# Tidying of the phase driver, helper signatures and helper names across the sync, scalar, vector and tensor programs

A Trainium2 kernel in raw Bass, reviewed for correctness before it was run.

## The reference

~~~python
import math
import jax, jax.numpy as jnp
from jax import lax
import numpy as np
D_MODEL = 2048
BATCH = 1
SEQ = 256
DEPTH = 1
MIX_WIDTH = D_MODEL
ATT_HEADS = 8
ATT_HEAD_DIM = (MIX_WIDTH // 2) // ATT_HEADS
ATT_WIDTH = ATT_HEADS * ATT_HEAD_DIM
DILATED_CONFIGS = ((128, 1), (512, 4), (2048, 16))
RET_HEADS = 8
RET_V_DIM = (MIX_WIDTH - ATT_WIDTH) // RET_HEADS
RET_K_DIM = RET_V_DIM // 2
RET_QK_WIDTH = RET_HEADS * RET_K_DIM
RET_WIDTH = RET_HEADS * RET_V_DIM
RET_CHUNK = 128
IN_WIDTHS = (ATT_WIDTH, ATT_WIDTH, ATT_WIDTH, RET_QK_WIDTH, RET_QK_WIDTH, RET_WIDTH, RET_WIDTH)
IN_WIDTH = sum(IN_WIDTHS)
IN_SPLITS = tuple(int(i) for i in np.cumsum(IN_WIDTHS)[:-1])
D_FF = ((8 * D_MODEL // 3 + 255) // 256) * 256
N_ADA = 9
EPS = 1e-6
kernel_name = 'hybrid_dilated_attn_retention_macaron_adaln'
def _rmsnorm(x, g):
    xf = x.astype(jnp.float32)
    y = xf * lax.rsqrt(jnp.mean(xf * xf, axis=-1, keepdims=True) + EPS)
    return (y * g.astype(jnp.float32)).astype(x.dtype)
def _modulate(h, shift, scale):
    return h * (1.0 + scale) + shift
def _swiglu(h, w_gate, w_up, w_down):
    return (jax.nn.silu(h @ w_gate) * (h @ w_up)) @ w_down
def _dilated_branch(q, k, v, window, dilation):
    b, s, h, dh = q.shape
    blk = window // dilation
    span = blk * dilation
    s_pad = -(-s // span) * span
    nb = s_pad // span
    pad = ((0, 0), (0, s_pad - s), (0, 0), (0, 0))
    def split(t):
        return jnp.pad(t, pad).reshape(b, nb, blk, dilation, h, dh)
    def with_prev(t):
        prev = jnp.pad(t, ((0, 0), (1, 0), (0, 0), (0, 0), (0, 0), (0, 0)))[:, :-1]
        return jnp.concatenate([prev, t], axis=2)
    qb = split(q)
    kk = with_prev(split(k))
    vv = with_prev(split(v))
    scores = jnp.einsum('bnqrhd,bnkrhd->bnrhqk', qb, kk).astype(jnp.float32) * (dh ** -0.5)
    qi = jnp.arange(blk)[:, None]
    kj = jnp.arange(2 * blk)[None, :]
    dist = qi + blk - kj
    band = (dist >= 0) & (dist <= blk)
    valid = band[None] & ((jnp.arange(nb)[:, None, None] > 0) | (kj >= blk)[None])
    scores = jnp.where(valid[:, None, None], scores, -jnp.inf)
    m = jnp.max(scores, axis=-1, keepdims=True)
    p = jnp.exp(scores - m)
    den = jnp.sum(p, axis=-1)
    o = jnp.einsum('bnrhqk,bnkrhd->bnqrhd', p, vv.astype(jnp.float32))
    o = o / jnp.transpose(den, (0, 1, 4, 2, 3))[..., None]
    lse = jnp.transpose(m[..., 0] + jnp.log(den), (0, 1, 4, 2, 3))
    o = o.reshape(b, s_pad, h, dh)[:, :s]
    lse = lse.reshape(b, s_pad, h)[:, :s]
    return o, lse
def _dilated_attention(q, k, v):
    outs, lses = [], []
    for window, dilation in DILATED_CONFIGS:
        o, lse = _dilated_branch(q, k, v, window, dilation)
        outs.append(o)
        lses.append(lse)
    w = jax.nn.softmax(jnp.stack(lses, axis=0), axis=0)
    return jnp.sum(w[..., None] * jnp.stack(outs, axis=0), axis=0)
def _rotate_every_two(t):
    t1 = t[..., ::2]
    t2 = t[..., 1::2]
    return jnp.stack([-t2, t1], axis=-1).reshape(t.shape)
def _retention(q, k, v, g):
    b, s, h, dk = q.shape
    dv = v.shape[-1]
    pos = jnp.arange(s, dtype=jnp.float32)
    angle = jnp.repeat(1.0 / (10000.0 ** jnp.linspace(0.0, 1.0, dk // 2, dtype=jnp.float32)), 2)
    theta = pos[:, None] * angle[None, :]
    cos = jnp.cos(theta)[None, :, None, :]
    sin = jnp.sin(theta)[None, :, None, :]
    q = q.astype(jnp.float32)
    k = k.astype(jnp.float32) * (dk ** -0.5)
    v = v.astype(jnp.float32)
    q = q * cos + _rotate_every_two(q) * sin
    k = k * cos + _rotate_every_two(k) * sin
    log_g = jnp.log(1.0 - 2.0 ** (-5.0 - jnp.arange(h, dtype=jnp.float32)))
    C = RET_CHUNK
    n = s // C
    qc = q.reshape(b, n, C, h, dk)
    kc = k.reshape(b, n, C, h, dk)
    vc = v.reshape(b, n, C, h, dv)
    idx = jnp.arange(C, dtype=jnp.float32)
    diff = idx[:, None] - idx[None, :]
    decay = jnp.where(diff[None] >= 0, jnp.exp(jnp.maximum(diff, 0.0)[None] * log_g[:, None, None]), 0.0)
    intra = jnp.einsum('bnihd,bnjhd->bnhij', qc, kc) * decay[None, None]
    intra = jnp.einsum('bnhij,bnjhe->bnihe', intra, vc)
    zeta = jnp.exp((C - 1.0 - idx)[None, :] * log_g[:, None])
    kv = jnp.einsum('bnjhd,bnjhe,hj->nbhde', kc, vc, zeta)
    g_chunk = jnp.exp(C * log_g)[None, :, None, None]
    def step(state, kv_c):
        return g_chunk * state + kv_c, state
    _, r_prev = lax.scan(step, jnp.zeros((b, h, dk, dv), jnp.float32), kv)
    xi = jnp.exp((idx + 1.0)[:, None] * log_g[None, :])
    cross = jnp.einsum('bnihd,nbhde->bnihe', qc, r_prev) * xi[None, None, :, :, None]
    o = (intra + cross).reshape(b, s, h, dv)
    mu = jnp.mean(o, axis=-1, keepdims=True)
    var = jnp.mean(jnp.square(o - mu), axis=-1, keepdims=True)
    o = ((o - mu) * lax.rsqrt(var + EPS)).reshape(b, s, h * dv)
    return o * jax.nn.silu(g.astype(jnp.float32))
def _token_mix(h, w_in, w_out):
    b, s, _ = h.shape
    proj = h @ w_in
    aq, ak, av, rq, rk, rv, rg = jnp.split(proj, IN_SPLITS, axis=-1)
    att = _dilated_attention(aq.reshape(b, s, ATT_HEADS, ATT_HEAD_DIM),
                             ak.reshape(b, s, ATT_HEADS, ATT_HEAD_DIM),
                             av.reshape(b, s, ATT_HEADS, ATT_HEAD_DIM)).reshape(b, s, ATT_WIDTH)
    ret = _retention(rq.reshape(b, s, RET_HEADS, RET_K_DIM),
                     rk.reshape(b, s, RET_HEADS, RET_K_DIM),
                     rv.reshape(b, s, RET_HEADS, RET_V_DIM), rg)
    y = jnp.concatenate([att, ret], axis=-1).astype(h.dtype)
    return y @ w_out
def setup_inputs(seed: int = 0) -> dict:
    key = jax.random.key(seed)
    ks = jax.random.split(key, 16)
    D = D_MODEL
    f32 = jnp.float32
    def nrm(k, shape, scale):
        return jax.random.normal(k, shape, f32) * scale
    def gain(k):
        return 1.0 + 0.01 * jax.random.normal(k, (DEPTH, D), f32)
    return {
        'x': jax.random.normal(ks[0], (BATCH, SEQ, D), f32),
        'c': jax.random.normal(ks[1], (BATCH, D), f32),
        'w_ada': nrm(ks[2], (DEPTH, D, N_ADA * D), 0.5 * D ** -0.5),
        'b_ada': nrm(ks[3], (DEPTH, N_ADA * D), 0.01),
        'g_ffn1': gain(ks[4]),
        'w1_gate': nrm(ks[5], (DEPTH, D, D_FF), D ** -0.5),
        'w1_up': nrm(ks[6], (DEPTH, D, D_FF), D ** -0.5),
        'w1_down': nrm(ks[7], (DEPTH, D_FF, D), D_FF ** -0.5),
        'g_mix': gain(ks[8]),
        'w_in': nrm(ks[9], (DEPTH, D, IN_WIDTH), D ** -0.5),
        'w_out': nrm(ks[10], (DEPTH, MIX_WIDTH, D), MIX_WIDTH ** -0.5),
        'g_ffn2': gain(ks[11]),
        'w2_gate': nrm(ks[12], (DEPTH, D, D_FF), D ** -0.5),
        'w2_up': nrm(ks[13], (DEPTH, D, D_FF), D ** -0.5),
        'w2_down': nrm(ks[14], (DEPTH, D_FF, D), D_FF ** -0.5),
        'g_final': 1.0 + 0.01 * jax.random.normal(ks[15], (D,), f32),
    }
def reference(x, c, w_ada, b_ada, g_ffn1, w1_gate, w1_up, w1_down, g_mix, w_in, w_out,
              g_ffn2, w2_gate, w2_up, w2_down, g_final):
    b = x.shape[0]
    for l in range(DEPTH):
        ada = (jax.nn.silu(c) @ w_ada[l] + b_ada[l]).reshape(b, N_ADA, 1, D_MODEL)
        sh1, sc1, gt1, sh2, sc2, gt2, sh3, sc3, gt3 = [ada[:, i] for i in range(N_ADA)]
        h = _modulate(_rmsnorm(x, g_ffn1[l]), sh1, sc1)
        x = x + 0.5 * gt1 * _swiglu(h, w1_gate[l], w1_up[l], w1_down[l])
        h = _modulate(_rmsnorm(x, g_mix[l]), sh2, sc2)
        x = x + gt2 * _token_mix(h, w_in[l], w_out[l])
        h = _modulate(_rmsnorm(x, g_ffn2[l]), sh3, sc3)
        x = x + 0.5 * gt3 * _swiglu(h, w2_gate[l], w2_up[l], w2_down[l])
    return _rmsnorm(x, g_final)
_drawn_inputs = setup_inputs
def setup_inputs(seed=0):
    import zlib
    import numpy as np
    out = dict(_drawn_inputs(seed))
    spreads = {}
    factors = {'b_ada': 5.944, 'g_ffn1': 8.0, 'g_mix': 8.0, 'g_ffn2': 8.0, 'g_final': 5.49}
    for name, (base, spread) in spreads.items():
        noise = np.random.default_rng([zlib.crc32(name.encode()), seed]).standard_normal(out[name].shape)
        drawn = base * np.exp(spread * noise) if base else spread * noise
        out[name] = __import__('jax').numpy.asarray(drawn.astype(out[name].dtype))
    for name, factor in factors.items():
        out[name] = (out[name] * factor).astype(out[name].dtype)
    return out
~~~

## The kernel before

This version passed the check below.

Parts that the change does not touch are left out, as marked.

~~~python
from contextlib import ExitStack
import numpy as np
import concourse.bass as bass
import concourse.mybir as mybir
F32 = mybir.dt.float32
F32R = mybir.dt.float32r
ALU = mybir.AluOpType
ACT = mybir.ActivationFunctionType
AX = mybir.AxisListType
P = 128
T = 256
D = 2048
DT = D // P
FF = 5632
GW = 512
NT = GW // P
KC = 2
CH = KC * GW
RING = 4
SETS = 2
HEADS = 8
DH = 128
DK = 64
MIX_IN = 6144
EPS = 1e-6
ATT_SCALE = DH ** -0.5
RET_SCALE = DK ** -0.5
NEG = -1.0e30
FA = 6
FB = FF // GW - FA
ADA_CHUNKS = DT // KC
ADA_STEPS = DT
EARLY_RING = 12
ACC = 2
ADA_REST = 2
HEADS_ADA = (27, 30, 43)
ROTATE_AT = (11, 12, 14, 15, 17, 18, 20, 21)
RET_CHUNK = 26
AQ, AK, AV, RQ, RK, RV, RG = 0, 8, 16, 24, 28, 32, 40
class Phase:
    def __init__(self, kind, bodies, kt, ada=0, norm=None, tile0=0, squares=None, heads=False):
        self.kind, self.bodies, self.ada, self.norm = kind, bodies, ada, norm
        self.tile0, self.squares, self.heads = tile0, squares, heads
# ... lines 44 to 46 left out
UP, DOWN, IN, OUT = "up", "down", "in", "out"
PHASES = [
# ... lines 49 to 62 left out
GATE_AFTER = {1: (0, 0.5), 6: (1, 1.0), 8: (2, 0.5)}
QUARTERS = DT // NT
ADA_FIRST = 2 * QUARTERS
ADA_ORDER = [q + QUARTERS * v for q in range(QUARTERS) for v in range(2)] + list(range(ADA_FIRST, 9 * D // GW))
# ... lines 67 to 80 left out
HEADS_AT = next(i for i, p in enumerate(PHASES) if p.heads)
def head_schedule():
    table = {}
    def put(chunk, *stages):
        table.setdefault(chunk, []).extend(stages)
    for h in range(HEADS):
# ... lines 87 to 113 left out
SCHEDULE = head_schedule()
TABLE = [("ident", P), ("ones_mean", P), ("eps", 2), ("rotate", P), ("cos", T), ("sin", T),
# ... lines 116 to 135 left out
EARLY = sum(n for _, n in TABLE[:3])
def build(nc, x_in_t, c_in_t, w_ada, b_ada_t, gains_t, w_all, table_t, out_t):
    with ExitStack() as ctx:
        def sb(name, shape, dt=F32):
            return ctx.enter_context(nc.sbuf_tensor(name, shape, dt))
        def sem(name):
            return ctx.enter_context(nc.semaphore(name))
# ... lines 143 to 170 left out
        HID_BYTES = FA * NT * 2 * T * 4
# ... lines 172 to 179 left out
        ps = ctx.enter_context(nc.psum_tensor("banks", [P, 8, 512], F32))
# ... lines 181 to 244 left out
        MISC = 4
        def group_out(g):
            return ps[:, 2 * g:2 * g + 2, :].rearrange("p b (n t) -> p (b n) t", t=T)
        def ahead_range(i, peeled):
            return range(PHASES[i].chunks - (RING if peeled else 0))
        def ahead(i, it, j):
            p = PHASES[i]
            return (it * p.chunks + (CHUNK0[i] + RING + j),
                    it * (p.chunks // RING) + (CHUNK0[i] + RING + j) // RING)
        def turned_o(h):
            return ps[:, 7 if h < 4 else 4 + (h - 4) // 2, h % 2 * T:h % 2 * T + T]
        def y_split(k):
            hi, lo = (AQ + k, AK + k) if k < HEADS else (RV + k - HEADS, RG + k - HEADS)
            return proj_r[:, hi, :], proj_r[:, lo, :]
        def row_bank(n):
            return 5 if n % 2 == 0 else 7
        def scaled(j):
            return (s2, s3)[j // 2 % 2][:, 2 * (j % 2):2 * (j % 2) + 2, :]
        def group_end(i, it, g):
            p = PHASES[i]
            return it * p.chunks + (RING + CHUNK0[i] + (g + 1) * p.group_chunks)
        def spread(total, j, n):
            return range(total * j // n, total * (j + 1) // n)
        def att_buf(s, h):
            flat = s[:, :, :].rearrange("p a t -> p (a t)")
            return flat[:, (h % 2) * 512:(h % 2) * 512 + 3 * P]
        def run_phases(eng, body, stage, after):
            for i, p in enumerate(PHASES):
                last = i == len(PHASES) - 1
                if p.heads:
                    def follow(chunk):
                        for name, n in SCHEDULE.get(chunk, ()):
                            if name in stage:
                                stage[name](n)
                    for it in range(p.bodies):
                        body(i, p, it, False, follow)
                    follow(p.chunks * p.bodies)
                elif i > 0:
                    with eng.Fori(0, p.bodies - 1 if last else p.bodies) as it:
                        body(i, p, it, False, None)
                    if last:
                        body(i, p, p.bodies - 1, True, None)
                after(i, p)
        def ada_part(p, it, j, total):
            if p.heads:
                j, n = it * p.chunks + j, HEADS_ADA[-1] - 1
            else:
                n = p.chunks - ADA_REST
            return spread(p.ada * total, j, n) if j < n else ()
        @block.sync
        def _(sp):
            def ada_chunk(group, k):
                sp.wait_ge(ada_step, group * ADA_STEPS + 2 * (k + 1))
                sp.dma_start(araw[:, k % RING, :], w_ada[bass.ds(group * ADA_CHUNKS + k, 1), :, :]
                             .rearrange("a p n -> (a p) n")).then_inc(ada_in[k % RING], 16)
            def w_chunk(number, slot):
                sp.wait_ge(lo_ready, number + 1)
                sp.dma_start(raw[:, slot, :], w_all[bass.ds(number, 1), :, :]
                             .rearrange("a p n -> (a p) n")).then_inc(raw_in[slot], 16)
            sp.dma_start(cc[:, 0, :], c_in_t).then_inc(const_in, 16)
            sp.dma_start(ada[:, :], b_ada_t).then_inc(const_in, 16)
            sp.dma_start(gain[:, :, :], gains_t).then_inc(const_in, 16)
            sp.dma_start(tab[:, 0:EARLY], table_t[:, 0:EARLY]).then_inc(const_in, 16)
            for q in range(QUARTERS):
                for n in range(2 * q, 2 * q + 2):
                    for k in range(ADA_CHUNKS):
                        number = ADA_CHUNKS * n + k
                        slot, before = number % EARLY_RING, number - EARLY_RING
                        if before >= 0 and k % 2 == 0:
                            sp.wait_ge(ada_step, 2 * RING + 2 * (before + 2))
                        elif before >= 0:
                            sp.wait_ge(ada_used, before // 2 + 1)
                        sp.dma_start(ada_early[:, slot, :], w_ada[number]).then_inc(early_in[slot], 16)
                        if n == 0 and k == RING - 1:
                            sp.dma_start(xs[:, :, :], x_in_t).then_inc(x_loaded, 16)
                        if (n, k) == ((1, ADA_CHUNKS - 1) if q == 0 else (2 * q, RING - 1)):
                            for c in range(4 * q, 4 * q + 4):
                                w_chunk(c, c % RING)
            for c in range(PHASES[0].chunks, PHASES[0].chunks + RING):
                w_chunk(c, c % RING)
            sp.dma_start(tab[:, EARLY:], table_t[:, EARLY:]).then_inc(table_in, 16)
            def body(i, p, it, peeled, follow):
                for j in ahead_range(i, peeled):
                    w_chunk(ahead(i, it, j)[0], j % RING)
                    for s in ada_part(p, it, j, ADA_CHUNKS):
                        ada_chunk((0 if p.heads else it * p.ada) + (ADA0[i] + s // ADA_CHUNKS), s % ADA_CHUNKS)
            run_phases(sp, body, {}, lambda i, p: None)
            for q in range(4):
                sp.wait_ge(out_ready, q + 1)
                sp.dma_start(out_t[:, 4 * q:4 * q + 4, :], xs[:, 4 * q:4 * q + 4, :]).then_inc(out_stored, 16)
            sp.wait_ge(out_stored, 64)
        @block.scalar
        def _(act):
            def w_hi(number, uses, slot):
                act.wait_ge(raw_in[slot], uses * 16 + 16)
                act.wait_ge(w_free, number + 1)
                nc.scalar.copy(whi[:, slot, :], raw[:, slot, :]).then_inc(hi_ready, 1)
            def square(n, q, tile, step):
                if n > 0:
                    act.wait_ge(part_ready, step)
                nc.scalar.activation(s2[:, :, :], xs[:, bass.ds(tile, NT), :], ACT.Square).then_inc(sq_ready, 1)
            def take_root(n):
                act.wait_ge(mean_ready, n + 1)
                nc.scalar.activation(root[:, :], ps[:, MISC, 0:T], ACT.Sqrt, bias=eps[:, 0:1]).then_inc(root_ready, 1)
            def modulate(n, pairs):
                for j in pairs:
                    act.wait_ge(xn_ready, 8 * n + j + 1)
                    for t in range(2):
                        k = 2 * j + t
                        ins = nc.scalar.activation(xsp[:, k, 0:T], scaled(j)[:, t, :], ACT.Identity,
                                                   bias=ada[:, 3 * n * DT + k:3 * n * DT + k + 1])
                    ins.then_inc(mod_hi, 1)
            def keep_v(m):
# ... lines 358 to 378 left out
                c = slice(HEADS * half, HEADS * half + HEADS)
                nc.scalar.activation(var[:, 2, c], var[:, 1, c], ACT.Sqrt).then_inc(std_ready, 1)
            def silu(half):
                act.wait_ge(in_kept, SETS + IN0[HEADS_AT + 1] - 1 + half)
                g = proj[:, RG + 4 * half:RG + 4 * half + 4, :]
                nc.scalar.activation(g, g, ACT.Silu).then_inc(g_silu, 1)
            def ret_hi(h):
                act.wait_ge(y_ret, h + 1)
                nc.scalar.copy(y_split(HEADS + h)[0], proj[:, RG + h, :]).then_inc(y_hi, 1)
            act.wait_ge(const_in, 64)
            nc.scalar.activation(cc[:, 1, :], cc[:, 0, :], ACT.Silu).then_inc(c_ready, 1)
            act.wait_ge(x_loaded, 16)
            for q in range(QUARTERS):
                if q > 0:
                    act.wait_ge(part_ready, q)
                square(0, q, NT * q, q)
            take_root(0)
            modulate(0, range(2))
            for c in range(4):
                w_hi(c, c // RING, c % RING)
            for q in range(1, QUARTERS):
                for c in range(4 * q, 4 * q + 4):
                    w_hi(c, c // RING, c % RING)
                modulate(0, range(2 * q, 2 * q + 2))
            def take_gate(done):
                act.wait_ge(w_free, done)
                nc.scalar.activation(s1[:, :, :], group_out(0), ACT.Silu).then_inc(silu_ready, 1)
            def hid_hi_part(i, p, it):
                act.wait_ge(hid_f32, it + (HID0[i] + 2))
                nc.scalar.copy(hid[:, bass.ds(it * NT + p.tile0, NT), 0:T], s3[:, :, :]).then_inc(hid_hi, 1)
            for c in range(PHASES[0].chunks, PHASES[0].chunks + RING):
                if c == PHASES[0].chunks + 2:
                    take_gate(RING + PHASES[0].chunks - 2)
                w_hi(c, c // RING, c % RING)
            hid_hi_part(0, PHASES[0], 0)
            def body(i, p, it, peeled, follow):
                def res_squares(g):
                    act.wait_ge(res_step, it * 2 + (SETS + RES0[i] + g + 1))
                    square(p.squares, None, it * 2 * NT + g * NT, it * 2 + (QUARTERS * p.squares + g))
                for j in ahead_range(i, peeled):
                    if p.kind == UP and j == p.group_chunks:
                        take_gate(group_end(i, it, 0))
                    if p.squares is not None and j == p.group_chunks + 1:
                        res_squares(0)
                    number, uses = ahead(i, it, j)
                    w_hi(number, uses, j % RING)
                    if follow:
                        follow(it * p.chunks + j)
                if p.kind == UP:
                    hid_hi_part(i, p, it)
                if p.squares is not None:
                    res_squares(1)
            def after(i, p):
                if p.squares is not None:
                    take_root(p.squares)
                    if p.squares < 3:
                        modulate(p.squares, range(DT // 2))
            run_phases(act, body, {"turn_v": keep_v, "exp": exp, "turn_p": keep_p, "attend": att_hi,
                                   "ret_out": keep_o, "std": std, "silu": silu, "split_ret": ret_hi}, after)
        @block.vector
        def _(dve):
            steps = [0]
            def then(ins):
                steps[0] += 1
                ins.then_inc(dve_step, 1)
                dve.wait_ge(dve_step, steps[0])
            def w_lo(number, slot):
                dve.wait_ge(hi_ready, number + 1)
                nc.vector.tensor_tensor(wlo[:, slot, :], raw[:, slot, :], whi[:, slot, :].bitcast(F32),
                                        ALU.subtract).then_inc(lo_ready, 1)
            def ada_mac(group, k, slot):
                chunk = k // KC
                src = araw[:, chunk % RING, (k % KC) * GW:(k % KC) * GW + GW]
                dst = acc[:, bass.ds(slot, 1), :].rearrange("p a n -> p (a n)")
                if k % KC == 0:
                    dve.wait_ge(ada_in[chunk % RING],
                                group * (16 * ADA_CHUNKS // RING)
                                + (chunk // RING + 1 - ADA_FIRST * ADA_CHUNKS // RING) * 16)
                if k == 0:
                    nc.vector.tensor_scalar(dst, src, cc[:, 1, 0:1], None, ALU.mult).then_inc(ada_step, 1)
                else:
                    dve.wait_ge(ada_step, group * ADA_STEPS + (2 * RING + k))
                    nc.vector.scalar_tensor_tensor(out=dst, in0=src, scalar=cc[:, 1, k:k + 1], in1=dst,
                                                   op0=ALU.mult, op1=ALU.add).then_inc(ada_step, 1)
            def ada_half(n, chunk):
                number = ADA_CHUNKS * n + chunk
                dve.wait_ge(early_in[number % EARLY_RING], 16 * (number // EARLY_RING + 1))
                for k in range(KC * chunk, KC * chunk + KC):
                    src, dst = ada_early[:, number % EARLY_RING, (k % KC) * GW:(k % KC) * GW + GW], acc[:, n % 2, :]
                    if k == 0:
                        ins = nc.vector.tensor_scalar(dst, src, cc[:, 1, 0:1], None, ALU.mult)
                    else:
                        dve.wait_ge(ada_step, 2 * RING + n * ADA_STEPS + KC * chunk + 2 * (k % KC))
                        ins = nc.vector.scalar_tensor_tensor(out=dst, in0=src, scalar=cc[:, 1, k:k + 1], in1=dst,
                                                             op0=ALU.mult, op1=ALU.add)
                    ins.then_inc(ada_step, 2)
            def ada_merge(n):
                dve.wait_ge(ada_used, ADA_CHUNKS // 2 * (n + 1))
                dve.wait_ge(ada_step, 2 * RING + (n + 1) * ADA_STEPS)
                nc.vector.tensor_tensor(acc[0:1, n % 2, :], ps[0:1, row_bank(n), :], acc[0:1, n % 2, :],
                                        ALU.add).then_inc(ada_merged, 1)
            def ada_keep(rnd, dst, n):
                dve.wait_ge(ada_turned, rnd + 1)
                nc.vector.tensor_reduce(asum[:, 0:n * NT], ps[:, 6:6 + n, :].rearrange("p b (n q) -> p (b n) q", q=P),
                                        AX.X, ALU.add).then_inc(asum_ready, 1)
                dve.wait_ge(asum_ready, rnd + 1)
                nc.vector.tensor_tensor(dst, asum_like(dst, n), dst, ALU.add).then_inc(ada_out, 1)
            def asum_like(dst, n):
                return asum[:, 0:n * NT] if len(dst.shape) == 2 else asum[:, 0:n * NT].rearrange(
                    "p (b n) -> p b n", b=n)
            def set_gate(layer, factor):
                c = slice((3 * layer + 2) * DT, (3 * layer + 3) * DT)
                then(nc.vector.tensor_scalar(gate[:, :], ada[:, c], factor, None, ALU.mult))
            def sum_squares(dst_q, step):
                dve.wait_ge(sq_ready, step + 1)
                nc.vector.tensor_reduce(s0[:, bass.ds(dst_q, 1), :].rearrange("p a t -> p (a t)"),
                                        s2[:, :, :].rearrange("p a t -> p t a"), AX.X, ALU.add).then_inc(part_ready, 1)
            def inverse_root(n):
                dve.wait_ge(root_ready, n + 1)
                then(nc.vector.reciprocal(rms[:, :], root[:, :]))
            def mod_scale(n, tiles, rounds):
                dve.wait_ge(ada_out, rounds)
                a = (3 * n + 1) * DT
                nc.vector.scalar_tensor_tensor(out=scl[:, tiles], in0=ada[:, a + tiles.start:a + tiles.stop], scalar=1.0,
                                               in1=gain[:, n, tiles], op0=ALU.add, op1=ALU.mult).then_inc(scl_ready, 1)
            def modulate(n, pairs):
                def lo(j):
                    dve.wait_ge(mod_hi, 8 * n + j + 1)
                    for t in range(2):
                        k = 2 * j + t
                        ins = nc.vector.scalar_tensor_tensor(
                            out=xsp[:, k, T:2 * T], in0=scaled(j)[:, t, :],
                            scalar=ada[:, 3 * n * DT + k:3 * n * DT + k + 1],
                            in1=xsp[:, k, 0:T].bitcast(F32), op0=ALU.add, op1=ALU.subtract)
                    ins.then_inc(mod_ready, 1)
                dve.wait_ge(scl_ready, pairs[0] // 2 + 1 if n == 0 else QUARTERS + n)
                for j in pairs:
                    if j >= 4:
# ... lines 517 to 526 left out
            def take_group(i, p, it, g):
                if p.kind == UP and g == 0:
                    return
                dve.wait_ge(w_free, group_end(i, it, g))
                r = group_out(g)
                if p.kind == UP:
                    dve.wait_ge(silu_ready, it + (HID0[i] + 2))
                    nc.vector.tensor_tensor(s3[:, :, :], s1[:, :, :], r, ALU.mult).then_inc(hid_f32, 1)
                elif p.kind == IN:
                    nc.vector.tensor_copy(proj[:, bass.ds(it * 2 * NT + (p.tile0 + g * NT), NT), :], r).then_inc(in_kept, 1)
                else:
                    for n in range(NT):
                        tile = it * 2 * NT + (g * NT + n)
                        x = xs[:, bass.ds(tile, 1), :].rearrange("p a t -> p (a t)")
                        ins = nc.vector.scalar_tensor_tensor(out=x, in0=r[:, n, :], scalar=gate[:, bass.ds(tile, 1)],
                                                             in1=x, op0=ALU.mult, op1=ALU.add)
                    ins.then_inc(res_step, 1)
            def hid_lo(i, p, it):
# ... lines 545 to 548 left out
            def mask_scores(h):
# ... lines 550 to 553 left out
                nc.vector.scalar_tensor_tensor(out=e, in0=ps[:, 4, 0:3 * P], scalar=ATT_SCALE, in1=mask,
                                               op0=ALU.mult, op1=ALU.add).then_inc(sc_masked, 1)
                dve.wait_ge(sc_masked, h + 1)
                nc.vector.tensor_reduce(mx[:, h % 2, 0:1], e[:, 0:P], AX.X, ALU.max)
                then(nc.vector.tensor_reduce(mx[:, h % 2, 1:2], e[:, P:3 * P], AX.X, ALU.max))
                nc.vector.tensor_scalar(nmx[:, h % 2, :], mx[:, h % 2, :], -1.0, None, ALU.mult).then_inc(max_ready, 1)
            def probs(h):
                dve.wait_ge(exp_ready, h + 1)
# ... lines 562 to 571 left out
            def rotated(j):
# ... lines 573 to 577 left out
                then(nc.vector.tensor_tensor(s3[:, 1, :], ps[:, 6, 0:T], sin, ALU.mult))
                nc.vector.tensor_tensor(x, s3[:, 0, :], s3[:, 1, :], ALU.add).then_inc(rot_kept, 1)
            def decayed(h):
                dve.wait_ge(ra_done, h + 1)
# ... lines 582 to 602 left out
            def gated(h):
# ... lines 604 to 606 left out
                nc.vector.tensor_tensor(g, turned_o(h), g, ALU.mult).then_inc(y_ret, 1)
            def heads_ada(n):
                group = ADA0[HEADS_AT] + n
                ada_keep(ROUND0[HEADS_AT] + n, ada[:, group * NT:(group + 1) * NT], 1)
# ... lines 611 to 649 left out
            hid_lo(0, PHASES[0], 0)
            def body(i, p, it, peeled, follow):
                def res_squares(g):
                    sum_squares(it * 2 + g, it * 2 + (QUARTERS * p.squares + g))
# ... lines 654 to 675 left out
                if p.ada and not p.heads:
                    ada_keep(it + ROUND0[i], ada[:, bass.ds(it * (p.ada * NT) + ADA0[i] * NT, p.ada * NT)], p.ada)
            def after(i, p):
                if i in GATE_AFTER:
                    dve.wait_ge(ada_out, ROUND0[i + 1])
                    set_gate(*GATE_AFTER[i])
                if p.squares is not None:
# ... lines 683 to 696 left out
        def _(pe):
            def halves(x):
                return lambda k: (x[:, k, 0:T], x[:, k, T:2 * T])
            def group_chunk(slot, x, k0, bank, last_k):
# ... lines 701 to 709 left out
                return ins
            def ada_turn(rnd, total, n, first=0):
                pe.wait_ge(ada_step, total * ADA_STEPS + 2 * RING)
                if rnd is not None:
                    pe.wait_ge(ada_out, rnd)
                for m in range(n):
                    for t in range(NT):
                        ins = nc.tensor.transpose(ps[:, 6 + m, t * P:t * P + P], acc[:, first + m, t * P:t * P + P], ident)
                ins.then_inc(ada_turned, 1)
            def mean(n):
                for q in range(QUARTERS):
                    pe.wait_ge(part_ready, QUARTERS * n + q + 1)
                    ins = nc.tensor.matmul(ps[:, MISC, 0:T], ones_mean, s0[:, q, :], start=(q == 0),
                                           stop=(q == QUARTERS - 1))
                ins.then_inc(mean_ready, 1)
            def turn_v(m):
                if m >= HEADS:
                    pe.wait_ge(in_kept, SETS + IN0[HEADS_AT] + 3 + (m - HEADS) // 4)
# ... lines 728 to 732 left out
                ins.then_inc(v_turned, 1)
            def scores(h):
                if h == 0:
                    pe.wait_ge(table_in, 16)
# ... lines 737 to 740 left out
                nc.tensor.matmul(ps[:, 4, 0:P], q[:, 0:P], k[:, 0:P], start=True, stop=True)
                nc.tensor.matmul(ps[:, 4, P:3 * P], q[:, P:T], k, start=True, stop=True).then_inc(sc_done, 1)
            def turn_p(h):
                pe.wait_ge(p_ready, h + 1)
                if h >= 1:
# ... lines 746 to 749 left out
                ins.then_inc(pt_done, 1)
            def attend(h):
                pe.wait_ge(pt_kept, h + 1)
                pe.wait_ge(v_kept, h + 1)
                if h >= 1:
                    pe.wait_ge(y_ready, h)
                rotated = sum(chunk < 3 * h + 4 for chunk in ROTATE_AT)
                if rotated:
                    pe.wait_ge(rot_kept, rotated)
                pt, v = att_buf(s1, h), proj[:, AV + h, :]
                nc.tensor.matmul(ps[:, 6, 0:T], v[:, 0:P], pt[:, 0:T], start=True, stop=False, skip_group_check=True)
                nc.tensor.matmul(ps[:, 6, P:T], v[:, P:T], pt[:, T:T + P], start=False, stop=True,
                                 skip_group_check=True).then_inc(ao_done, 1)
            def rotate_tile(j):
                pe.wait_ge(in_kept, SETS + IN0[HEADS_AT] + j // 4 + 1)
                pe.wait_ge(y_ready, sum(3 * h + 4 <= ROTATE_AT[j] for h in range(HEADS)))
                if j >= 1:
                    pe.wait_ge(rot_kept, j)
                nc.tensor.matmul(ps[:, 6, 0:T], rotate, proj[:, RQ + j, :], start=True, stop=True).then_inc(rot_done, 1)
            def ret_scores(h):
                if h == 0:
                    pe.wait_ge(rot_kept, HEADS)
# ... lines 772 to 775 left out
                q, k = proj[rows, RQ + h // 2, :], proj[rows, RK + h // 2, :]
                nc.tensor.matmul(ps[:, 4, 0:T], k[:, 0:P], q, start=True, stop=True)
                nc.tensor.matmul(ps[:, 4, T:T + P], k[:, P:T], q[:, P:T], start=True, stop=True).then_inc(ra_done, 1)
            def ret_out(h):
                pe.wait_ge(ra_kept, h + 1)
                pe.wait_ge(v_kept, HEADS + h + 1)
# ... lines 782 to 785 left out
                a, v = att_buf(s2, h), proj[:, RV + h, :]
                nc.tensor.matmul(ps[:, 5, 0:P], a[:, 0:P], v[:, 0:P], start=True, stop=True)
                nc.tensor.matmul(ps[:, 5, P:T], a[:, P:T], v[:, 0:P], start=True, stop=False)
                nc.tensor.matmul(ps[:, 5, P:T], a[:, T:T + P], v[:, P:T], start=False, stop=True).then_inc(ro_done, 1)
            def turn_o(h):
                pe.wait_ge(ro_norm, h + 1)
                if h < 2:
                    pe.wait_ge(v_kept, 2 * HEADS)
                elif h < 4:
                    pe.wait_ge(y_ret, 2)
                else:
                    pe.wait_ge(ra_kept if h < 6 else ro_kept, HEADS)
                for t in range(2):
                    ins = nc.tensor.transpose(turned_o(h)[:, t * P:t * P + P], proj[:, RV + h, t * P:t * P + P], ident)
                ins.then_inc(rt_done, 1)
            def heads_ada(n):
                pe.wait_ge(y_ready, HEADS)
                pe.wait_ge(rot_kept, HEADS)
                ada_turn(ROUND0[HEADS_AT] + n, ADA0[HEADS_AT] + n + 1, 1, n % ACC)
            def ada_half(n, chunk):
                if chunk == 1 and n >= 2:
                    pe.wait_ge(ada_merged, n - 1)
                    pe.wait_ge(ada_out, n // 2)
                number = ADA_CHUNKS * n + chunk
                pe.wait_ge(early_in[number % EARLY_RING], 16 * (number // EARLY_RING + 1))
                for k in range(KC):
                    ins = nc.tensor.matmul(ps[0:1, row_bank(n), :], cc[:, 1, KC * chunk + k:KC * chunk + k + 1],
                                           ada_early[:, number % EARLY_RING, k * GW:k * GW + GW], start=(chunk == 1 and k == 0),
                                           stop=(chunk == ADA_CHUNKS - 1 and k == KC - 1))
                ins.then_inc(ada_used, 1)
            def first_pair(c):
                g, k0 = c % 4 // 2, NT * (c // 4) + KC * (c % 2)
                pe.wait_ge(lo_ready, RING + c + 1)
                pe.wait_ge(mod_ready, k0 // 2 + 1)
                group_chunk(c % RING, halves(xsp), k0, 2 * g, DT - 1).then_inc(w_free, 1)
            pe.wait_ge(const_in, 64)
            pe.wait_ge(c_ready, 1)
            for q in range(QUARTERS):
                for n in range(2 * q, 2 * q + 2):
                    for k in range(1, ADA_CHUNKS, 2):
                        ada_half(n, k)
                        if q > 0 and n == 2 * q:
                            for c in {3: (0, 1, 2), 5: (3,)}.get(k, ()):
                                first_pair(4 * (q - 1) + c)
                if q == 0:
                    mean(0)
                pe.wait_ge(ada_merged, 2 * q + 2)
                ada_turn(q if q else None, 2 * q + 2, 2)
            for c in range(4 * QUARTERS - 4, 4 * QUARTERS):
                first_pair(c)
            def set_out(i, bodies, g):
                if PHASES[i].kind == UP:
                    pe.wait_ge(hid_f32 if g else silu_ready, bodies + (HID0[i] + 1))
                elif PHASES[i].kind == IN:
                    pe.wait_ge(in_kept, bodies * 2 + (SETS - 1 + g + IN0[i]))
                else:
                    pe.wait_ge(res_step, bodies * 2 + (SETS - 1 + g + RES0[i]))
            def body(i, p, it, peeled, follow):
                x = y_split if p.kind == OUT else halves(hid if p.kind == DOWN else xsp)
                for g in range(2):
                    if i > 0:
                        set_out(i - 1, PHASES[i - 1].bodies, g)
                    set_out(i, it, g)
                    for j in range(p.group_chunks):
                        c = g * p.group_chunks + j
                        pe.wait_ge(lo_ready, it * p.chunks + (RING + CHUNK0[i] + c + 1))
                        if p.norm is not None and g == 0:
                            pe.wait_ge(mod_ready, 8 * p.norm + j + 1)
                        if p.kind == OUT and g == 0:
                            pe.wait_ge(y_ready, KC * (j + 1))
                        if p.kind == DOWN and g == 0 and j in (0, p.group_chunks - 2):
                            pe.wait_ge(hid_ready, HID0[i] - (j == 0))
                        group_chunk(c % RING, x, KC * j, 2 * g, KC * p.group_chunks - 1).then_inc(w_free, 1)
                        if follow:
                            follow(it * p.chunks + c)
                if p.ada and not p.heads:
                    ada_turn(it + ROUND0[i], it * p.ada + (ADA0[i] + p.ada), p.ada)
            def after(i, p):
                if p.squares is not None:
                    mean(p.squares)
            def run():
                for i, p in enumerate(PHASES):
                    if p.heads:
                        def follow(chunk):
                            for name, n in SCHEDULE.get(chunk, ()):
                                if name in stage:
                                    stage[name](n)
                        for it in range(p.bodies):
                            body(i, p, it, False, follow)
                        follow(p.chunks * p.bodies)
                    elif i > 0:
                        with pe.Fori(0, p.bodies) as it:
                            body(i, p, it, False, None)
                    after(i, p)
            stage = {"turn_v": turn_v, "scores": scores, "turn_p": turn_p, "attend": attend, "rotate": rotate_tile,
                     "ret_scores": ret_scores, "ret_out": ret_out, "turn_o": turn_o, "ada": heads_ada}
            run()
def chunks(w):
    k, n = w.shape
    return w.reshape(k // (KC * P), KC, P, n // GW, GW).transpose(3, 0, 2, 1, 4).reshape(n // GW, k // (KC * P), P, CH)
def columns(v):
    return np.ascontiguousarray(v.reshape(-1, P).T)
def weights_in_order(w1_gate, w1_up, w1_down, w_in, w_out, w2_gate, w2_up, w2_down):
    total = sum(p.chunks * p.bodies for p in PHASES)
    flat = np.empty((total, P, CH), np.float32)
    at = 0
    def put(part):
        nonlocal at
        part = part.reshape(-1, P, CH)
        flat[at:at + len(part)] = part
        at += len(part)
    def swiglu(gate, up, down):
        gate, up, down = chunks(gate), chunks(up), chunks(down)
        cut = FA * NT // KC
        for first, last in ((0, FA), (FA, FA + FB)):
            for g in range(first, last):
                both = np.stack([gate[g], up[g]])
                if at == 0:
                    both = both.reshape(2, QUARTERS, 2, P, CH).transpose(1, 0, 2, 3, 4)
                put(both)
            put(down[:, :cut] if first == 0 else down[:, cut:])
    swiglu(w1_gate, w1_up, w1_down)
    put(chunks(w_in))
    put(chunks(w_out))
    swiglu(w2_gate, w2_up, w2_down)
    return flat
def kernel(x, c, w_ada, b_ada, g_ffn1, w1_gate, w1_up, w1_down, g_mix, w_in, w_out,
           g_ffn2, w2_gate, w2_up, w2_down, g_final):
    import concourse.bacc as _bacc
    from concourse.bass_utils import run_bass_kernel_spmd as _run
    nc = _bacc.Bacc("TRN2", target_bir_lowering=False, num_devices=1)
    arrays = {
        "x_t": np.ascontiguousarray(x[0].T.reshape(DT, P, T).transpose(1, 0, 2)),
        "c_t": columns(c[0]),
        "w_ada_chunks": chunks(w_ada[0])[ADA_ORDER].reshape(-1, P, CH),
        "b_ada_t": columns(b_ada[0]),
        "gains_t": np.stack([columns(g_ffn1[0]), columns(g_mix[0]), columns(g_ffn2[0]), columns(g_final)], 1),
# ... lines 923 to 926 left out
    args = [nc.dram_tensor(name, a.shape, F32, kind="ExternalInput").ap() for name, a in arrays.items()]
    out = nc.dram_tensor("out_t", (P, DT, T), F32, kind="ExternalOutput").ap()
    build(nc, *args, out)
    r = _run(nc, [arrays], core_ids=[0])
    got = r.results[0]["out_t"]
    return np.ascontiguousarray(got.transpose(1, 0, 2).reshape(D, T).T)[None]
~~~

## The change

The tensor engine carried its own copy of the loop over phases. It now shares `run_phases` with the other engines, and a `peel` flag tells the driver not to split off the last trip. An unused argument of `square` goes, the small `asum_like` helper is folded into `ada_keep`, `first_pair` takes the name `first_chunk` because it handles one chunk, and a literal 4 becomes `QUARTERS`. The instruction stream of every engine is meant to stay as it was.

~~~diff
--- before.py
+++ after.py
@@ -267,11 +267,11 @@
             return range(total * j // n, total * (j + 1) // n)
         def att_buf(s, h):
             flat = s[:, :, :].rearrange("p a t -> p (a t)")
             return flat[:, (h % 2) * 512:(h % 2) * 512 + 3 * P]
-        def run_phases(eng, body, stage, after):
+        def run_phases(eng, body, stage, after, peel=True):
             for i, p in enumerate(PHASES):
-                last = i == len(PHASES) - 1
+                last = peel and i == len(PHASES) - 1
                 if p.heads:
                     def follow(chunk):
                         for name, n in SCHEDULE.get(chunk, ()):
                             if name in stage:
@@ -328,9 +328,9 @@
                     w_chunk(ahead(i, it, j)[0], j % RING)
                     for s in ada_part(p, it, j, ADA_CHUNKS):
                         ada_chunk((0 if p.heads else it * p.ada) + (ADA0[i] + s // ADA_CHUNKS), s % ADA_CHUNKS)
             run_phases(sp, body, {}, lambda i, p: None)
-            for q in range(4):
+            for q in range(QUARTERS):
                 sp.wait_ge(out_ready, q + 1)
                 sp.dma_start(out_t[:, 4 * q:4 * q + 4, :], xs[:, 4 * q:4 * q + 4, :]).then_inc(out_stored, 16)
             sp.wait_ge(out_stored, 64)
         @block.scalar
@@ -338,9 +338,9 @@
             def w_hi(number, uses, slot):
                 act.wait_ge(raw_in[slot], uses * 16 + 16)
                 act.wait_ge(w_free, number + 1)
                 nc.scalar.copy(whi[:, slot, :], raw[:, slot, :]).then_inc(hi_ready, 1)
-            def square(n, q, tile, step):
+            def square(n, tile, step):
                 if n > 0:
                     act.wait_ge(part_ready, step)
                 nc.scalar.activation(s2[:, :, :], xs[:, bass.ds(tile, NT), :], ACT.Square).then_inc(sq_ready, 1)
             def take_root(n):
@@ -390,9 +390,9 @@
             act.wait_ge(x_loaded, 16)
             for q in range(QUARTERS):
                 if q > 0:
                     act.wait_ge(part_ready, q)
-                square(0, q, NT * q, q)
+                square(0, NT * q, q)
             take_root(0)
             modulate(0, range(2))
             for c in range(4):
                 w_hi(c, c // RING, c % RING)
@@ -413,9 +413,9 @@
             hid_hi_part(0, PHASES[0], 0)
             def body(i, p, it, peeled, follow):
                 def res_squares(g):
                     act.wait_ge(res_step, it * 2 + (SETS + RES0[i] + g + 1))
-                    square(p.squares, None, it * 2 * NT + g * NT, it * 2 + (QUARTERS * p.squares + g))
+                    square(p.squares, it * 2 * NT + g * NT, it * 2 + (QUARTERS * p.squares + g))
                 for j in ahead_range(i, peeled):
                     if p.kind == UP and j == p.group_chunks:
                         take_gate(group_end(i, it, 0))
                     if p.squares is not None and j == p.group_chunks + 1:
@@ -481,12 +481,12 @@
                 dve.wait_ge(ada_turned, rnd + 1)
                 nc.vector.tensor_reduce(asum[:, 0:n * NT], ps[:, 6:6 + n, :].rearrange("p b (n q) -> p (b n) q", q=P),
                                         AX.X, ALU.add).then_inc(asum_ready, 1)
                 dve.wait_ge(asum_ready, rnd + 1)
-                nc.vector.tensor_tensor(dst, asum_like(dst, n), dst, ALU.add).then_inc(ada_out, 1)
-            def asum_like(dst, n):
-                return asum[:, 0:n * NT] if len(dst.shape) == 2 else asum[:, 0:n * NT].rearrange(
-                    "p (b n) -> p b n", b=n)
+                total = asum[:, 0:n * NT]
+                if len(dst.shape) == 3:
+                    total = total.rearrange("p (b n) -> p b n", b=n)
+                nc.vector.tensor_tensor(dst, total, dst, ALU.add).then_inc(ada_out, 1)
             def set_gate(layer, factor):
                 c = slice((3 * layer + 2) * DT, (3 * layer + 3) * DT)
                 then(nc.vector.tensor_scalar(gate[:, :], ada[:, c], factor, None, ALU.mult))
             def sum_squares(dst_q, step):
@@ -809,12 +809,13 @@
                 number = ADA_CHUNKS * n + chunk
                 pe.wait_ge(early_in[number % EARLY_RING], 16 * (number // EARLY_RING + 1))
                 for k in range(KC):
                     ins = nc.tensor.matmul(ps[0:1, row_bank(n), :], cc[:, 1, KC * chunk + k:KC * chunk + k + 1],
-                                           ada_early[:, number % EARLY_RING, k * GW:k * GW + GW], start=(chunk == 1 and k == 0),
+                                           ada_early[:, number % EARLY_RING, k * GW:k * GW + GW],
+                                           start=(chunk == 1 and k == 0),
                                            stop=(chunk == ADA_CHUNKS - 1 and k == KC - 1))
                 ins.then_inc(ada_used, 1)
-            def first_pair(c):
+            def first_chunk(c):
                 g, k0 = c % 4 // 2, NT * (c // 4) + KC * (c % 2)
                 pe.wait_ge(lo_ready, RING + c + 1)
                 pe.wait_ge(mod_ready, k0 // 2 + 1)
                 group_chunk(c % RING, halves(xsp), k0, 2 * g, DT - 1).then_inc(w_free, 1)
@@ -825,15 +826,15 @@
                     for k in range(1, ADA_CHUNKS, 2):
                         ada_half(n, k)
                         if q > 0 and n == 2 * q:
                             for c in {3: (0, 1, 2), 5: (3,)}.get(k, ()):
-                                first_pair(4 * (q - 1) + c)
+                                first_chunk(4 * (q - 1) + c)
                 if q == 0:
                     mean(0)
                 pe.wait_ge(ada_merged, 2 * q + 2)
                 ada_turn(q if q else None, 2 * q + 2, 2)
             for c in range(4 * QUARTERS - 4, 4 * QUARTERS):
-                first_pair(c)
+                first_chunk(c)
             def set_out(i, bodies, g):
                 if PHASES[i].kind == UP:
                     pe.wait_ge(hid_f32 if g else silu_ready, bodies + (HID0[i] + 1))
                 elif PHASES[i].kind == IN:
@@ -862,25 +863,11 @@
                     ada_turn(it + ROUND0[i], it * p.ada + (ADA0[i] + p.ada), p.ada)
             def after(i, p):
                 if p.squares is not None:
                     mean(p.squares)
-            def run():
-                for i, p in enumerate(PHASES):
-                    if p.heads:
-                        def follow(chunk):
-                            for name, n in SCHEDULE.get(chunk, ()):
-                                if name in stage:
-                                    stage[name](n)
-                        for it in range(p.bodies):
-                            body(i, p, it, False, follow)
-                        follow(p.chunks * p.bodies)
-                    elif i > 0:
-                        with pe.Fori(0, p.bodies) as it:
-                            body(i, p, it, False, None)
-                    after(i, p)
-            stage = {"turn_v": turn_v, "scores": scores, "turn_p": turn_p, "attend": attend, "rotate": rotate_tile,
-                     "ret_scores": ret_scores, "ret_out": ret_out, "turn_o": turn_o, "ada": heads_ada}
-            run()
+            run_phases(pe, body, {"turn_v": turn_v, "scores": scores, "turn_p": turn_p, "attend": attend,
+                                  "rotate": rotate_tile, "ret_scores": ret_scores, "ret_out": ret_out,
+                                  "turn_o": turn_o, "ada": heads_ada}, after, peel=False)
 def chunks(w):
     k, n = w.shape
     return w.reshape(k // (KC * P), KC, P, n // GW, GW).transpose(3, 0, 2, 1, 4).reshape(n // GW, k // (KC * P), P, CH)
 def columns(v):
~~~

## The check

The check is the build for the chip, then a run in the instruction-level simulator with its race detector on. The run must end, and the outputs must be finite and agree with the reference within bounds. The ways it can end:

A. it passes
B. a data race: two accesses to the same memory (SBUF, PSUM or DRAM) that nothing orders, a PSUM bank conflict among them
C. a semaphore race: a wait that different increments can meet, or an increment or clear that is not ordered with a wait and can change what the wait sees
D. deadlock or hang: instructions wait on each other for ever, whether the build finds the cycle, the simulator stops, or the run times out
E. NaN or inf turns up in an output or on the way
F. wrong values: finite, but they differ from the reference by more than the check allows
G. a read of memory that was never written or still holds another tile's data, or an access out of bounds
H. the build refuses the kernel: no space, an operand or instruction that the hardware rules do not allow, or a check of the builder such as low-precision accumulation
I. the chip stops the program with an error

## The review, before the run

The previous version passed, so the question is whether any engine's instructions, waits or operands differ after the edit.

**Tensor driver (most control flow touched).** The old `run()` had three cases:
- A heads phase was unrolled in Python with `follow`, then ended with `follow(p.chunks * p.bodies)`.
- Any other phase with `i > 0` ran under `pe.Fori(0, p.bodies)`.
- `after(i, p)` ran every time, phase 0 included.

`run_phases` has the same three cases in the same order. With `peel=False`, `last = peel and i == len(PHASES) - 1` is False for every phase. The bound `p.bodies - 1 if last else p.bodies` is then `p.bodies`, and the extra `body(i, p, p.bodies - 1, True, None)` is never emitted. Tensor `body` has the signature `(i, p, it, peeled, follow)` and does not use `peeled`.

The stage dictionary has the same nine keys and functions, all defined before the call. `follow` now reads the parameter `stage`, so the stage order inside a chunk still comes from `SCHEDULE`.

**Counts over the last phase.** The tensor engine must consume every chunk. SP and ACT run RING = 4 chunks ahead, so their peeled last trip covers `PHASES[i].chunks - RING`. Those callers omit `peel`, get True, and keep their split. The vector engine's call is not shown, but its body takes `peeled` and the default preserves its behaviour. Tensor waits such as `it * p.chunks + (RING + CHUNK0[i] + c + 1)` and the `w_free` increments therefore run over the same trips. No semaphore gains or loses a step.

**`square`.** The dropped `q` was never read in the body.
- Opening calls: `square(0, NT * q, q)` gives tiles 0, 4, 8, 12 with steps 0 to 3.
- Residual calls pass tile `it * 2 * NT + g * NT` and step `it * 2 + (QUARTERS * p.squares + g)`, the same expressions moved one position left.
- A stale four-argument call would be a Python error. Both visible calls are updated. The omitted scalar lines belong to the head stages, which have no reason to square `xs`.

So `sq_ready` and `part_ready` count as before, and `s2` is overwritten only behind the same wait.

**`ada_keep`.** `total` is `asum[:, 0:n * NT]`, rearranged to `[P, n, NT]` when `dst` has three dimensions. The old test was `== 2 else`, the new one `== 3`; these differ only for a rank other than 2 or 3. The visible destinations, in `heads_ada` and the vector body, are two-dimensional slices of `ada`. The opening rounds turn two groups, which suits a `[P, 2, 4]` destination. The name `total` is local and shadows nothing used there. The `asum_ready` wait still stands between the reduce and the add.

**Output stores.** QUARTERS = 16 // 4 = 4, so there are four DMAs of 16 increments each. The closing `sp.wait_ge(out_stored, 64)` is met exactly.

**`first_chunk`.** Both calls are renamed. The bank `2 * g`, `k0`, the slot and the waits on `lo_ready` and `mod_ready` are unchanged.

**`ada_half` on the tensor engine.** Only a line break was added. `start=(chunk == 1 and k == 0)` still opens the row group once, and `row_bank(n)` still alternates 5 and 7. PSUM accumulation and bank use are as before.

**Memory, space, dtypes, numerics.** No allocation, shape, dtype, DMA pattern or arithmetic operation changes. There is no new uninitialised read, and no new pair of accesses to order.

**Least trust.** The omitted regions deserve it: a leftover use of `asum_like` or `first_pair`, or a four-argument `square`, would stop the build. These helpers are local to one engine's program, and their natural callers are all visible and updated, so the risk is small.

Chances: A 96%, B 0.5%, C 0.5%, D 0.5%, E 0.3%, F 0.7%, G 0.2%, H 1.2%, I 0.1%.

Forecast: A.

## The result

The version passed the check.

## Which parts matter

Each of these was run through the same check:

- the change without its part at lines 485 to 488 (from `nc.vector.tensor_tensor(dst, asum_like(dst, n), dst, ALU.add).then_inc`) of the kernel before: passed the check

## Why

The version passes because, read line by line, every engine still issues the same instructions with the same waits. The run that counts is the pass of the whole change. The rest is code reading.

**The tensor driver.** This is the largest move. The old `run()` and `run_phases` take the same three paths: a heads phase unrolled with `follow`, other phases with `i > 0` in a `Fori`, and `after(i, p)` every time. With `peel=False`, `last = peel and i == len(PHASES) - 1` is false for each phase. The loop bound is then `p.bodies`, and no extra body follows. The nine stage entries keep their keys and functions. The order of stages inside a chunk still comes from `SCHEDULE`.

**The default of the flag.** SP and ACT issue chunk numbers from `(it * p.chunks + (CHUNK0[i] + RING + j)`, so they run RING = 4 chunks ahead. On the peeled trip, `range(PHASES[i].chunks - (RING if peeled else 0))` drops the last four. Had the default been False, SP would have asked for `w_all` at four numbers past its last chunk, an access out of bounds by this count (not run).

The opposite slip, leaving out `peel=False` on the tensor engine, looks harmless. Its `body` never reads `peeled`, so a loop over `p.bodies - 1` trips plus one unrolled trip does the same work (not run). By this reading, `peel=False` passed for SP or ACT would have mattered; the flag forgotten on the tensor engine would have lengthened the program by the unrolled trip.

**`square`.** The removed `q` was never read. The new calls, `square(0, NT * q, q)` and the one in `res_squares`, keep tile and step in order. Had one call kept four arguments, Python would have raised a TypeError while the program was built (not run). Had the definition lost `tile` in place of `q`, the body's `tile` would have had no binding in the code shown, a NameError while the program was built (not run). The order on `s2` is untouched: after the first quarter, each square waits on `part_ready`, which the vector engine raises after reading `s2`.

**`ada_keep`.** `total` is the flat slice of `asum`, rearranged only for a three-dimensional `dst`. The old helper rearranged for any rank but two. The two agree for ranks two and three. The wait `dve.wait_ge(asum_ready, rnd + 1)` still stands between the reduce that writes `asum` and the add that reads it. The version that keeps `asum_like` but takes the rest of the change also passed, so both forms satisfy the check and nothing else in the change depends on the inlining.

**The stores.** DT = 2048 / 128 = 16 and NT = 512 / 128 = 4, so QUARTERS = 4. Four DMAs at 16 make the 64 that `sp.wait_ge(out_stored, 64)` asks for. A constant giving fewer than four would have left SP waiting for ever (not run).

**The remaining edits.** `first_chunk` replaces `first_pair` at its definition and at both calls. The matmul in `ada_half` gains only a line break: `start=(chunk == 1 and k == 0)` is unchanged.

**What is not settled.** No run removes any other part alone. No instruction listing of the two versions was compared, so identity of the streams is read from the code, not measured.

## On a chip

No run on a chip is shown, and the code gives it no new instruction over the version before. Open there is the accuracy of the table functions: the Trainium skill's page "ScalarE: Activation LUTs" says the `Sqrt` table is generated to a loose error budget and advises measuring, and `take_root` and the `std` stage use `Sqrt`. Whether the simulator models those tables is supported by nothing shown.

## The review in hindsight

The forecast was right. The deciding step was the comparison of the two drivers case by case, ending in "The bound `p.bodies - 1 if last else p.bodies` is then `p.bodies`", together with the check that the other callers "omit `peel`, get True, and keep their split". The review also found that the old and new rank tests in `ada_keep` "differ only for a rank other than 2 or 3"; the passing run that keeps `asum_like` agrees with this.

One point was left half used. The review noted that the tensor `body` "does not use `peeled`", but did not draw the consequence: by reading, the tensor trips come out the same with either value of the flag. That makes the driver merge safer than the review argued, and leaves the default for the other callers as the side that had to be right.

## What to carry to other kernels

When several engines' private loops are merged into one driver with a flag, write out the trips for each caller and each flag value, and check the default against callers the change does not touch. Find which bodies read the flag: here the sync and scalar bodies take the short last trip through `ahead_range`, the tensor body does not read it, and the vector body is partly left out. For a removed argument or an inlined helper, check every call and every operand rank that reaches it, and confirm that the semaphore wait between producer and consumer is still in place.
